# A change to a kernel

A Trainium2 kernel in raw Bass. Each change is traced through the code before it is run; then its result is given, and at the end why.

## The inputs

From the reference program:

~~~python
D_MODEL = 2048
BATCH = 1
SEQ = 512
DEPTH = 1
DEC_BATCH = 1
DEC_SEQ = 64
PAST_LEN = 1024
CHUNK = 64
N_HEADS = D_MODEL // 256
HEAD_DIM = 128
D_ATTN = N_HEADS * HEAD_DIM
D_CONV = D_MODEL // 2
CONV_WIDTH = 31
Q_BLOCK = 128
EPS = 1e-6
D_IN = 4 * D_ATTN + N_HEADS + 3 * D_CONV + 2 * D_MODEL
kernel_name = "fox_conformer_gated_hybrid_stream_step"
_drawn_inputs = setup_inputs
def setup_inputs(seed: int = 0) -> dict:
    key = jax.random.key(seed)
    ks = jax.random.split(key, 24)
    n = jax.random.normal
    D = D_MODEL
    return {
        "x_prompt": n(ks[0], (BATCH, SEQ, D), jnp.float32),
        "x_sample": n(ks[1], (DEC_BATCH, DEC_SEQ, D), jnp.float32),
        "c_prompt": n(ks[2], (BATCH, D), jnp.float32),
        "c_sample": n(ks[3], (DEC_BATCH, D), jnp.float32),
        "cache_k": n(ks[4], (DEPTH, DEC_BATCH, PAST_LEN, N_HEADS, HEAD_DIM), jnp.float32),
        "cache_v": n(ks[5], (DEPTH, DEC_BATCH, PAST_LEN, N_HEADS, HEAD_DIM), jnp.float32),
        "cache_logf": jax.nn.log_sigmoid(3.0 + 0.5 * n(ks[6], (DEPTH, DEC_BATCH, PAST_LEN, N_HEADS), jnp.float32)),
        "state_conv": 0.5 * n(ks[7], (DEPTH, DEC_BATCH, CONV_WIDTH - 1, D_CONV), jnp.float32),
        "w_ada": 0.3 * D ** -0.5 * n(ks[8], (DEPTH, D, 3 * D), jnp.float32),
        "b_ada": 0.02 * n(ks[9], (DEPTH, 3 * D), jnp.float32),
        "norm_g": 1.0 + 0.05 * n(ks[10], (DEPTH, D), jnp.float32),
        "w_in": D ** -0.5 * n(ks[11], (DEPTH, D, D_IN), jnp.float32),
        "b_f": 3.0 + 0.5 * n(ks[12], (DEPTH, N_HEADS), jnp.float32),
        "q_norm_g": 1.0 + 0.05 * n(ks[13], (DEPTH, HEAD_DIM), jnp.float32),
        "k_norm_g": 1.0 + 0.05 * n(ks[14], (DEPTH, HEAD_DIM), jnp.float32),
        "conv_w": CONV_WIDTH ** -0.5 * n(ks[15], (DEPTH, CONV_WIDTH, D_CONV), jnp.float32),
        "conv_b": 0.02 * n(ks[16], (DEPTH, D_CONV), jnp.float32),
        "conv_ln_g": 1.0 + 0.05 * n(ks[17], (DEPTH, D_CONV), jnp.float32),
        "conv_ln_b": 0.02 * n(ks[18], (DEPTH, D_CONV), jnp.float32),
        "w_oa": D_ATTN ** -0.5 * n(ks[19], (DEPTH, D_ATTN, D), jnp.float32),
        "w_ob": D_CONV ** -0.5 * n(ks[20], (DEPTH, D_CONV, D), jnp.float32),
        "w_out": D ** -0.5 * n(ks[21], (DEPTH, D, D), jnp.float32),
    }
def setup_inputs(seed=0):
    import zlib
    import numpy as np
    out = dict(_drawn_inputs(seed))
    spreads = {}
    factors = {'cache_k': 8.0,
     'cache_v': 8.0,
     'cache_logf': 8.0,
     'state_conv': 3.671,
     'q_norm_g': 8.0,
     'conv_b': 8.0,
     'conv_ln_g': 27.187,
     'conv_ln_b': 64.0}
    for name, (base, spread) in spreads.items():
        noise = np.random.default_rng([zlib.crc32(name.encode()), seed]).standard_normal(out[name].shape)
        drawn = base * np.exp(spread * noise) if base else spread * noise
        out[name] = __import__('jax').numpy.asarray(drawn.astype(out[name].dtype))
    for name, factor in factors.items():
        out[name] = (out[name] * factor).astype(out[name].dtype)
    return out
~~~

## The kernel

This version passes the check below. Parts that the changes do not touch are left out, as marked.

~~~python
from contextlib import ExitStack
import concourse.bass as bass
from concourse import mybir
F32 = mybir.dt.float32
F32R = mybir.dt.float32r
ACT = mybir.ActivationFunctionType
ALU = mybir.AluOpType
AX = mybir.AxisListType
P = 128
D = 2048
KT = D // P
NP = 512
NS = 64
T = NP + NS
HC = T // 2
H = 8
PAST = 1024
CT = PAST // P
QB = NP // P
# ... lines 20 to 28 left out
G_PAST = NP
G_NEW = NP + PAST
GW = NP + PAST + NS
UK = 8
UW = UK * P
RING = 4
LEAD = 3
AHEAD = 7
AK = 4
# ... lines 38 to 55 stand in the diff
    with ctx:
        top = [((nc.sbuf_base + 63) // 64) * 64]
        def room(nbytes):
            at = top[0]
            top[0] += (nbytes + 31) // 32 * 32
            return at
        def place(name, shape, at, dt=F32):
            return nc.alloc_sbuf_tensor_at(name, shape, dt, offset=at)
        def sb(name, shape, dt=F32):
            n = 4
            for s in shape[1:]:
                n *= s
            return place(name, shape, room(n), dt)
        TB = T * 4
# ... lines 70 to 72 left out
        ones = sb("ones", [P, P])
        ident = sb("ident", [P, P])
        upto = sb("upto", [P, P])
        after = sb("after", [P, P])
# ... lines 77 to 81 left out
        pick = sb("pick", [4, 2])
        ada_rows = sb("ada_rows", [4, AW])
        b_ada = sb("b_ada", [P, 3 * KT])
        norm_g = sb("norm_g", [P, KT])
        mod = sb("mod", [P, 2 * KT, 2])
        gate = sb("gate", [P, KT, 2])
# ... lines 88 to 96 stand in the diff
        logf = sb("logf", [P, 5, H])
        logf_past = sb("logf_past", [P, CT, H])
# ... lines 99 to 107 left out
        s_at = top[0]
        h_hi = place("h_hi", [P, KT, T], h_hi_at, F32R)
        h_lo = place("h_lo", [P, KT, T], h_lo_at, F32R)
        x_t = place("x_t", [P, KT, T], x_at)
        y_a = place("y_a", [P, H, T], x_at)
        cv = place("cv", [P, H + 1, T], x_at + H * TB)
        yb_hi = place("yb_hi", [P, H, T], h_hi_at, F32R)
        yb_lo = place("yb_lo", [P, H, T], h_hi_at + H * TB, F32R)
        mg_hi = place("mg_hi", [P, KT, T], h_lo_at, F32R)
        mg_lo = place("mg_lo", [P, KT, T], x_at, F32R)
# ... lines 118 to 123 stand in the diff
        vf = sb("vf", [P, T])
        sq = sb("sq", [P, T])
# ... lines 126 to 135 left out
        ext = sb("ext", [P, EXT])
        acc = sb("acc", [P, ACCW])
# ... lines 138 to 143 stand in the diff
        b_at = top[0]
        assert b_at + 4 * TB <= s_m_at
        mu = place("mu", [P, T], b_at)
# ... lines 147 to 157 left out
        ps = ctx.enter_context(nc.psum_tensor("ps", [P, 8, 512], F32))
        g_dram = nc.dram_tensor("g_scratch", [H, GW], F32, kind="Internal").ap()
        gb_dram = nc.dram_tensor("silu_gb_scratch", [H, P, T], F32, kind="Internal").ap()
        m_dram = nc.dram_tensor("sigmoid_m_scratch", [2 * KT, P, T], F32, kind="Internal").ap()
        def sem(name):
            return ctx.enter_context(nc.semaphore(name))
        const_in = sem("const_in")
# ... lines 165 to 167 left out
        zeroed = sem("zeroed")
        w_landed = [sem(f"w_landed{r}") for r in range(RING)]
        hi_ready, lo_ready, w_used = sem("hi_ready"), sem("lo_ready"), sem("w_used")
        tile_evac = sem("tile_evac")
        silu_c = sem("silu_c")
        sqx_ready, sqx_used = sem("sqx_ready"), sem("sqx_used")
# ... lines 174 to 183 stand in the diff
        qkn_ready, k_stored, v_stored = sem("qkn_ready"), sem("k_stored"), sem("v_stored")
        vt_done, vtok_ready = sem("vt_done"), sem("vtok_ready")
# ... lines 186 to 189 left out
        gb_stored, m_stored = sem("gb_stored"), sem("m_stored")
# ... lines 191 to 195 left out
        gb_landed = [sem(f"gb_landed{r}") for r in range(2)]
        yb_ready, ya_hi_ready, ya_lo_ready = sem("yb_ready"), sem("ya_hi_ready"), sem("ya_lo_ready")
        yb_hi_ready, yb_lo_ready = sem("yb_hi_ready"), sem("yb_lo_ready")
        m_landed = [sem(f"m_landed{r}") for r in range(2)]
        gate_ready = sem("gate_ready")
        merged, mg_hi_ready, mg_lo_ready = sem("merged"), sem("mg_hi_ready"), sem("mg_lo_ready")
        c_evac = sem("c_evac")
# ... lines 203 to 206 left out
        def banks(b):
            return ps[:, b:b + 2, 0:HC]
        def halves(ap):
            return ap.rearrange("p (c n) -> p c n", c=2)
        def uses(q):
            return 16 * (q + 1)
        block = ctx.enter_context(nc.Block())
# ... lines 214 to 220 stand in the diff
            for g in range(4):
# ... lines 222 to 227 stand in the diff
            with sp.Fori(0, KT) as g:
# ... lines 229 to 240 stand in the diff
                    load_unit(A0 + A_STEPS * i + u + AHEAD, (u + AHEAD) % RING)
                    if u == 0:
# ... lines 243 to 245 left out
                        sp.dma_start(g_b[:], g_dram[bass.ds(i, 1), :].to_broadcast([P, GW])).then_inc(g_landed, 16)
# ... lines 247 to 263 left out
                    if u == 15:
                        sp.wait_ge(tile_evac, 8 * i + 8)
                        sp.dma_start(gb_dram[i], s_gb[:]).then_inc(gb_stored, 16)
                sp.wait_ge(tile_evac, 8 * i + 9)
                sp.dma_start(m_dram[i], s_m[:]).then_inc(m_stored, 16)
            sp.wait_ge(gb_stored, 16 * H)
            def b_turn(t):
                for u in range(4):
                    sp.wait_ge(lo_ready, B0 + 4 * t + u + AHEAD - RING + 1)
# ... lines 273 to 287 stand in the diff
                for r in range(2):
                    sp.wait_ge(merged, 2 * t)
                    sp.dma_start(m_in[:, r, 0], m_dram[2 * t + r]).then_inc(m_landed[r], 16)
                    sp.dma_start(m_in[:, r, 1], m_dram[2 * t + r + KT]).then_inc(m_landed[r], 16)
                    for u in (2 * r, 2 * r + 1):
                        sp.wait_ge(lo_ready, C0 + 4 * t + u + AHEAD - RING + 1)
# ... lines 294 to 317 left out
        def _(pool):
# ... lines 319 to 331 left out
                               pattern=[[-1, P]], channel_multiplier=1).then_inc(masks_ready, 1)
# ... lines 333 to 338 stand in the diff
                pool.tensor_tensor(ch_sum[:], ch_sum[:], cv[:, i], ALU.add).then_inc(summed, 1)
            pool.wait_ge(centred, 1)
            pool.memset(sq_sum[:], 0.0).then_inc(sq_summed, 1)
            with pool.Fori(0, H) as i:
                pool.wait_ge(sqb_ready, i + 1)
                pool.wait_ge(sq_summed, i + 1)
# ... lines 345 to 351 stand in the diff
            c_hi = c_parts[:, 0:4 * KT].rearrange("p (k r) -> p k r", r=4)[:, :, 0:2]
            act.activation(c_hi, c_silu[:], ACT.Copy).then_inc(silu_c, 1)
            for k in range(KT):
# ... lines 355 to 358 left out
                act.activation(sq_x[:, k % 4], x_t[:, k], ACT.Square).then_inc(sqx_ready, 1)
            def hi(slot, use, prior=None):
                act.wait_ge(w_landed[slot], use)
                if prior is not None:
                    act.wait_ge(w_used, prior)
                act.activation(w_hi[:, slot], w_raw[:, slot], ACT.Copy).then_inc(hi_ready, 1)
            for n in range(LEAD):
                hi(n, uses(0))
# ... lines 367 to 386 stand in the diff
                    return act.activation(dst, banks(2 * (t % 2)), func)
                def norm_root(n, bank):
                    act.wait_ge(ss_done, 2 * i + n + 1)
                    act.wait_ge(qkn_ready, 2 * i + n)
                    act.activation(halves(rs[:]), banks(bank), ACT.Sqrt, scale=1.0 / P, bias=eps_c[:]).then_inc(std_ready, 1)
# ... lines 392 to 399 left out
                for u in range(A_STEPS):
# ... lines 401 to 444 left out
                    if u == 14:
                        act.wait_ge(gb_stored, 16 * i)
                        evac(6, halves(s_gb[:]), ACT.Silu).then_inc(tile_evac, 1)
                    if u == 15:
                        act.wait_ge(tr_done, 5 * i + 5)
# ... lines 450 to 456 stand in the diff
                    for u in (2 * r, 2 * r + 1):
# ... lines 458 to 490 stand in the diff
                for r in range(2):
                    for u in (2 * r, 2 * r + 1):
                        hi((u + LEAD) % RING, uses(C0 // 4 + t + (u + LEAD) // RING), C0 + 4 * t + u)
                    act.wait_ge(merged, 2 * t + r + 1)
                    act.activation(mg_hi[:, 2 * t + r], merge[:], ACT.Copy).then_inc(mg_hi_ready, 1)
            def gate_rows(t):
                act.wait_ge(w_used, D0 + D_STEPS * t + 5)
                act.activation(ada_rows[:], ps[0:4, X, 0:AW], ACT.Copy).then_inc(rows_ready, 1)
# ... lines 499 to 508 left out
        def _(dve):
            base, turn, per, k = [0], [None], [0], [0]
            def step(ins):
                ins.then_inc(chain, 1)
                k[0] += 1
                dve.wait_ge(chain, base[0] + k[0] if turn[0] is None else turn[0] * per[0] + base[0] + k[0])
            def enter(i, n):
                base[0], k[0] = base[0] + k[0], 0
                turn[0], per[0] = i, n
            def leave(turns, first=0):
# ... lines 519 to 524 stand in the diff
            c_part = c_parts[:, 0:4 * KT].rearrange("p (k r) -> p k r", r=4)
            dve.tensor_tensor(c_part[:, :, 2:4], c_silu[:], c_part[:, :, 0:2].bitcast(F32), ALU.subtract).then_inc(parts_ready, 1)
            def lo(ready, slot):
                dve.wait_ge(hi_ready, ready)
                dve.tensor_tensor(w_lo[:, slot], w_raw[:, slot], w_hi[:, slot].bitcast(F32), ALU.subtract).then_inc(lo_ready, 1)
            for n in range(LEAD):
# ... lines 531 to 562 stand in the diff
                    if w == 0:
                        step(dve.tensor_scalar(acc[:], ext[:, 0:ACCW], conv_w[:, 0:1], conv_w[:, W:W + 1], ALU.mult, ALU.add))
                    elif w < W - 1:
                        step(dve.scalar_tensor_tensor(out=acc[:], in0=ext[:, w:w + ACCW], scalar=conv_w[:, w:w + 1],
                                                      in1=acc[:], op0=ALU.mult, op1=ALU.add))
                    else:
                        for a0, n, c0 in ((0, NP, 0), (S_ST, NS, NP)):
                            dve.scalar_tensor_tensor(out=out[:, c0:c0 + n], in0=ext[:, w + a0:w + a0 + n],
                                                     scalar=conv_w[:, w:w + 1], in1=acc[:, a0:a0 + n],
                                                     op0=ALU.mult, op1=ALU.add).then_inc(conv_done, 1)
            CONV = [range(0, 4)] + [range(4 + 3 * j, 7 + 3 * j) for j in range(9)]
            CONV_STEPS = W - 1
# ... lines 575 to 581 stand in the diff
                    dve.wait_ge(std_ready, 2 * i + n + 1)
                    step(dve.reciprocal(rs[:], rs[:]))
                    dve.scalar_tensor_tensor(out=dst[:], in0=dst[:], scalar=qk_g[:, n:n + 1], in1=rs[:],
                                             op0=ALU.mult, op1=ALU.mult).then_inc(qkn_ready, 1)
# ... lines 586 to 642 left out
            def b_los(t, work=lambda r: None):
                for r in range(2):
                    for u in (2 * r, 2 * r + 1):
                        lo(B0 + 4 * t + u + LEAD + 1, (u + LEAD) % RING)
                    work(r)
# ... lines 648 to 655 stand in the diff
            dve.wait_ge(gb_stored, 16 * H)
# ... lines 657 to 683 stand in the diff
            with dve.Fori(0, KT // 2) as t:
                enter(t, 2)
                for r in range(2):
# ... lines 687 to 689 left out
                    bank = 4 * r
# ... lines 691 to 728 left out
                out_tile(KT // 2 - 1, r)
# ... lines 730 to 735 stand in the diff
                    mm = pe.matmul(ps[:, X + c, 0:HC], ones[:], sq_x[:, k % 4, c * HC:(c + 1) * HC], start=(k == 0), stop=(k == KT - 1))
                mm.then_inc(sqx_used, 1)
            def columns(slot, ready, k0, bank, start, stop):
                pe.wait_ge(hi_ready, ready)
                pe.wait_ge(lo_ready, ready)
                for kk in range(AK):
                    cs = c_parts[:, 4 * (k0 + kk):4 * (k0 + kk) + P]
                    for n, w in enumerate((w_hi, w_lo)):
# ... lines 744 to 761 stand in the diff
                for wp, xp in ((whi, xhi), (whi, xlo), (wlo, xhi)):
                    for c in range(2):
                        mm = pe.matmul(out[:, c], wp[:, kk * P:(kk + 1) * P], xp[:, c * HC:(c + 1) * HC],
# ... lines 765 to 767 left out
            def unit(ready, slot, bank, src, k0, start, stop):
                pe.wait_ge(hi_ready, ready)
                pe.wait_ge(lo_ready, ready)
                for kk in range(UK):
# ... lines 772 to 797 stand in the diff
                    pe.wait_ge(sq_ready, 2 * i + n + 1)
                    for c in range(2):
                        mm = pe.matmul(ps[:, bank + c, 0:HC], ones[:], sq[:, c * HC:(c + 1) * HC], start=True, stop=True)
                    mm.then_inc(ss_done, 1)
                def scores(n, bank, q, keys, evacuated):
                    pe.wait_ge(sc_evac, 7 * i + evacuated)
                    pe.matmul(ps[0:q.shape[1], bank, 0:keys.shape[1]], q, keys, start=True, stop=True).then_inc(sc_done, 1)
                def prompt_scores(b):
                    scores(b, X + b % 2, qn[:, P * b:P * (b + 1)], kn[:, 0:P * (b + 1)], max(b - 1, 0))
                def turn_probs(b):
# ... lines 808 to 810 left out
                    for j in range(b + 1):
                        mm = pe.transpose(ps[:, Z, P * j:P * (j + 1)], s_p[:, b % 2, P * j:P * (j + 1)], ident[:])
                    mm.then_inc(tr_done, 1)
                def values(b):
                    pe.wait_ge(pt_ready, 6 * i + b + 1)
                    pe.wait_ge(pv_evac, 5 * i + b)
                    for j in range(b + 1):
                        mm = pe.matmul(ps[:, V, 0:P], v_tok[:, j], p_t[:, j], start=(j == 0), stop=(j == b))
                    mm.then_inc(pv_done, 1)
                for u in range(A_STEPS):
                    t, half = divmod(u, 2)
                    if half == 0:
# ... lines 823 to 828 stand in the diff
                        square_sum(1, Z)
                    if u == 6:
                        pe.wait_ge(tile_evac, 8 * i + 4)
# ... lines 832 to 834 left out
                        pe.transpose(ps[0:NS, V, 0:P], vf[:, NP:T], ident[:]).then_inc(vt_done, 1)
# ... lines 836 to 863 left out
                    if u == 15:
# ... lines 865 to 869 left out
                        pe.matmul(ps[:, V, 0:NS], v_tok[0:NS, QB], pn_t[:], start=False, stop=True).then_inc(pv_done, 1)
            def b_turn(t):
                for u in range(4):
                    if u % 2 == 0:
                        pe.wait_ge(tile_evac, 8 * H + 2 * t + u // 2)
                    unit(B0 + 4 * t + u + 1, u, 2 * (u // 2), h_parts, UK * (u % 2), u % 2 == 0, u % 2 == 1)
            def column_sum(src, done):
# ... lines 877 to 893 stand in the diff
                for r in range(2):
# ... lines 895 to 900 stand in the diff
            merge_turn(0, first=True)
            with pe.Fori(1, KT // 2) as t:
                merge_turn(t)
            def out_turn(t, first=False):
                def part(u, r, half):
                    if half == 0 and not first:
                        pe.wait_ge(y_ready, 6 * t + 3 * r - 3)
                    unit(D0 + D_STEPS * t + u + 1, u % RING, 2 * r, (mg_hi, mg_lo), UK * half, half == 0, half == 1)
                def gate_part(u, k):
# ... lines 910 to 923 stand in the diff
def kernel(**inp):
    import numpy as np
# ... lines 926 to 937 left out
    ada = inp["w_ada"][0].reshape(KT // AK, AK, P, 3 * KT, P)[:, :, :, order + list(range(n_mod, 3 * KT))]
    ada = ada.reshape(KT // AK, AK, P, 3 * KT // 2, AW).transpose(3, 0, 2, 1, 4).reshape(3 * KT // 2, KT // AK, P, UW)
# ... lines 940 to 942 left out
    parts, at = {}, 0
    for name, n in (("q", DA), ("k", DA), ("v", DA), ("f", H), ("ga", DA), ("gl", DA), ("gg", DA), ("gb", DA), ("ma", D), ("mb", D)):
        parts[name] = w_in[:, at:at + n]
# ... lines 946 to 957 stand in the diff
        "c": c.T.reshape(KT, P, 2).transpose(1, 0, 2),
        "b_ada": np.concatenate([b_cols[:, order], b_cols[:, n_mod:]], 1),
# ... lines 960 to 966 stand in the diff
        "k_past": inp["cache_k"][0, 0].transpose(1, 2, 0),
        "v_past": inp["cache_v"][0, 0].reshape(CT, P, H, P).transpose(2, 1, 0, 3).reshape(H, P, PAST),
        "conv_w": np.concatenate([inp["conv_w"][0].T, inp["conv_b"][0][:, None]], 1).reshape(H, P, W + 1),
# ... lines 970 to 986 left out
    return tuple(np.ascontiguousarray(v) for v in (
        y[None, :NP], y[None, NP:],
        kv["k"][None, None, :NP], kv["v"][None, None, :NP],
        got["logf_p"].transpose(1, 0, 2).reshape(1, 1, NP, H), conv["conv_p"],
        kv["k"][None, None, NP:], kv["v"][None, None, NP:],
        got["logf_s"][None, None], conv["conv_s"]))
~~~

## The check

Each version is built for the chip and then run in the instruction-level simulator with its race detector on. The run must end, and the outputs must be finite and agree with the reference within bounds. A version can fail by a data race, a semaphore race, a deadlock, NaN or inf, wrong values, a read of memory that it has not written, or a refusal by the build. The simulator fills memory that was never written with NaN and refuses most reads of bytes that still belong to an earlier tile.

## Change 1, to the kernel above

~~~diff
--- before.py
+++ after.py
@@ -38,18 +38,26 @@
 AW = 2 * P
 A_TILES = 8
 A_STEPS = 2 * A_TILES
-B_TURNS = (2 * KT - H) // 2
+EARLY = 2
+EW = EARLY * P + H
+N_PRE = 4
+M_PRE = EARLY + N_PRE // 2
+B_TURNS = (2 * KT - H - M_PRE) // 2
 N_ADA = RING * KT
 N_A = H * A_STEPS
 N_B = 4 * B_TURNS
 N_C = 2 * KT
 D_STEPS = 8
 N_D = D_STEPS * KT // 2
-A0 = N_ADA
+PRE0 = N_ADA
+A0 = PRE0 + N_PRE
 B0 = A0 + N_A
 C0 = B0 + N_B
 D0 = C0 + N_C
 N_UNITS = D0 + N_D
+CENTRE_TURN = 2
+LN_TURN = CENTRE_TURN + H // 2
+assert B_TURNS == LN_TURN + H // 2
 X, Y, Z, V = 4, 5, 6, 7
 def build(nc, a, o):
     ctx = ExitStack()
@@ -88,9 +96,6 @@
         qk_g = sb("qk_g", [P, 2])
         ln_gb = sb("ln_gb", [P, H, 2])
         ln_cur = sb("ln_cur", [P, 2])
-        w_f = sb("w_f", [P, KT, H])
-        w_f_hi = sb("w_f_hi", [P, KT, H], F32R)
-        w_f_lo = sb("w_f_lo", [P, KT, H], F32R)
         b_f = sb("b_f", [P, 5, H])
         z_f = sb("z_f", [P, 5, H])
         e_f = sb("e_f", [P, 5, H])
@@ -118,6 +123,11 @@
         sq_x = place("sq_x", [P, 4, T], s_at)
         rstd_x = place("rstd_x", [P, T], s_at + 4 * TB)
         g_rows = place("g_rows", [H, GW], s_at + 5 * TB)
+        early_at = s_at + 5 * TB + 4 * GW
+        w_early = place("w_early", [P, KT, EW], early_at)
+        early_hi = place("early_hi", [P, EW + P - H], early_at + 4 * KT * EW, F32R)
+        early_lo = place("early_lo", [P, EW + P - H], early_at + 4 * KT * EW + 4 * (EW + P), F32R)
+        f_rows = place("f_rows", [H, T], early_at + 4 * KT * EW + 8 * (EW + P))
         g_b = sb("g_b", [P, GW])
         qn = sb("qn", [P, T])
         kn = sb("kn", [P, T])
@@ -138,6 +148,7 @@
         s_m_at = top[0]
         s_m = sb("s_m", [P, T])
         end_a = top[0]
+        assert early_at + 4 * KT * EW + 8 * (EW + P) + TB <= s_m_at
         top[0] = s_at
         ya_hi = sb("ya_hi", [P, H, T], F32R)
         ya_lo = sb("ya_lo", [P, H, T], F32R)
@@ -174,10 +185,13 @@
         rstdx_ready, rinv_ready = sem("rstdx_ready"), sem("rinv_ready")
         xn_ready = sem("xn_ready")
         mod_ready = sem("mod_ready")
-        parts_ready, pick_ready = sem("parts_ready"), sem("pick_ready")
+        parts_ready = sem("parts_ready")
         rows_ready, cols_done = sem("rows_ready"), sem("cols_done")
+        pick_ready = sem("pick_ready")
         h_ready, h_hi_ready, h_lo_ready = sem("h_ready"), sem("h_hi_ready"), sem("h_lo_ready")
-        wf_hi_ready, wf_lo_ready = sem("wf_hi_ready"), sem("wf_lo_ready")
+        early_landed, early_hi_ready, early_lo_ready, early_used = (sem(n) for n in ("early_landed", "early_hi_ready", "early_lo_ready", "early_used"))
+        f_rows_ready, f_turned, pre_evac = sem("f_rows_ready"), sem("f_turned"), sem("pre_evac")
+        gp_done = sem("gp_done")
         f_done, f_act, logf_ready, logf_stored = sem("f_done"), sem("f_act"), sem("logf_ready"), sem("logf_stored")
         g_done, g_rows_ready, g_stored, g_landed = sem("g_done"), sem("g_rows_ready"), sem("g_stored"), sem("g_landed")
         sq_ready, ss_done, std_ready = sem("sq_ready"), sem("ss_done"), sem("std_ready")
@@ -214,7 +228,7 @@
         @block.sync
         def _(sp):
             for dst, src in ((c_in, a["c"]), (b_ada, a["b_ada"]), (norm_g, a["norm_g"]), (qk_g, a["qk_g"]),
-                             (ln_gb, a["ln_gb"]), (w_f, a["w_f"]), (b_f, a["b_f"]), (logf_past, a["logf_past"])):
+                             (ln_gb, a["ln_gb"]), (b_f, a["b_f"]), (logf_past, a["logf_past"])):
                 sp.dma_start(dst[:], src).then_inc(const_in, 16)
             def load_unit(n, slot):
                 sp.dma_start(w_raw[:, slot], a["w"][n]).then_inc(w_landed[slot], 16)
@@ -222,6 +236,7 @@
                 sp.dma_start(x_t[:, 4 * g:4 * g + 4], a["x"][:, 4 * g:4 * g + 4]).then_inc(x_landed[g], 16)
             for n in range(RING):
                 load_unit(n, n)
+            sp.dma_start(w_early[:], a["w_early"]).then_inc(early_landed, 16)
             for n in range(RING, AHEAD):
                 sp.wait_ge(lo_ready, n - RING + 1)
                 load_unit(n, n % RING)
@@ -229,12 +244,22 @@
                 for u in range(4):
                     sp.wait_ge(lo_ready, 4 * g + u + AHEAD - RING + 1)
                     load_unit(4 * g + u + AHEAD, (u + AHEAD) % RING)
-            sp.wait_ge(logf_ready, 1)
-            sp.dma_start(o["logf_p"], logf[:, 0:QB]).then_inc(logf_stored, 16)
-            sp.dma_start(o["logf_s"], logf[NS:P, QB]).then_inc(logf_stored, 16)
+            def store_pre(k):
+                sp.wait_ge(pre_evac, k + 1)
+                sp.dma_start(m_dram[H + k], s_m[:]).then_inc(m_stored, 16)
+            for u in range(N_PRE):
+                sp.wait_ge(lo_ready, PRE0 + u + AHEAD - RING + 1)
+                load_unit(PRE0 + u + AHEAD, (u + AHEAD) % RING)
+                if u == 1:
+                    sp.wait_ge(logf_ready, 1)
+                    sp.dma_start(o["logf_p"], logf[:, 0:QB]).then_inc(logf_stored, 16)
+                    sp.dma_start(o["logf_s"], logf[NS:P, QB]).then_inc(logf_stored, 16)
+                if u >= 1:
+                    store_pre(u - 1)
             sp.wait_ge(g_rows_ready, 4)
             sp.dma_start(g_dram, g_rows[:]).then_inc(g_stored, 16)
             sp.wait_ge(g_stored, 16)
+            store_pre(M_PRE - 1)
             with sp.Fori(0, H) as i:
                 for u in range(A_STEPS):
                     sp.wait_ge(lo_ready, A0 + A_STEPS * i + u + AHEAD - RING + 1)
@@ -273,15 +298,14 @@
                     load_unit(B0 + 4 * t + u + AHEAD, (u + AHEAD) % RING)
                     if u % 2:
                         sp.wait_ge(tile_evac, 8 * H + 2 * t + u // 2 + 2)
-                        sp.dma_start(m_dram[2 * t + H + u // 2], s_m[:]).then_inc(m_stored, 16)
-            with sp.Fori(0, 7) as t:
+                        sp.dma_start(m_dram[2 * t + H + M_PRE + u // 2], s_m[:]).then_inc(m_stored, 16)
+            with sp.Fori(0, LN_TURN) as t:
                 b_turn(t)
-            with sp.Fori(0, 4) as t:
+            with sp.Fori(0, H // 2) as t:
                 for r in range(2):
                     sp.wait_ge(yb_ready, 2 * t)
                     sp.dma_start(gb_in[:, r], gb_dram[2 * t + r]).then_inc(gb_landed[r], 16)
-                b_turn(t + 7)
-            b_turn(11)
+                b_turn(t + LN_TURN)
             sp.wait_ge(m_stored, 16 * 2 * KT)
             sp.wait_ge(yb_lo_ready, H)
             with sp.Fori(0, KT // 2) as t:
@@ -333,6 +357,8 @@
             pool.wait_ge(rinv_ready, 1)
             with pool.Fori(0, KT) as i:
                 pool.tensor_tensor(x_t[:, i], x_t[:, i], rstd_x[:], ALU.mult).then_inc(xn_ready, 1)
+                pool.wait_ge(early_hi_ready, i + 1)
+                pool.tensor_tensor(early_lo[:, 0:EW], w_early[:, i], early_hi[:, 0:EW].bitcast(F32), ALU.subtract).then_inc(early_lo_ready, 1)
             with pool.Fori(0, H + 1) as i:
                 pool.wait_ge(conv_done, 2 * (i + 1))
                 pool.wait_ge(summed, i)
@@ -345,7 +371,7 @@
                 pool.tensor_tensor(sq_sum[:], sq_sum[:], sq_b[:], ALU.add).then_inc(sq_summed, 1)
         @block.scalar
         def _(act):
-            act.wait_ge(const_in, 16 * 8)
+            act.wait_ge(const_in, 16 * 7)
             act.activation(c_silu[:], c_in[:], ACT.Silu).then_inc(silu_c, 1)
             act.wait_ge(zeroed, 1)
             act.wait_ge(silu_c, 1)
@@ -367,20 +393,50 @@
             act.wait_ge(sqx_used, KT)
             act.wait_ge(masks_ready, 1)
             act.activation(halves(rstd_x[:]), banks(X), ACT.Sqrt, scale=1.0 / D, bias=eps_c[:]).then_inc(rstdx_ready, 1)
-            with act.Fori(0, KT) as g:
+            act.wait_ge(early_landed, 16)
+            act.wait_ge(zeroed, 3)
+            def ada_group(g, first=False, second=False):
                 for u in range(4):
-                    hi((u + LEAD) % RING, uses(g + (u + LEAD) // RING), 4 * g + u)
+                    hi((u + LEAD) % RING, uses(g + (u + LEAD) // RING), 4 * g + u if not (first and u == 0) else None)
+                    if u == 1 and not first:
+                        h_part(g - 1, first=second)
                 act.wait_ge(w_used, 4 * g + 4)
                 act.activation(ada_rows[:], ps[0:4, 0, 0:AW], ACT.Copy).then_inc(rows_ready, 1)
-                act.wait_ge(h_ready, 2 * g + 2)
-                act.activation(h_hi[:, g], x_t[:, g], ACT.Copy).then_inc(h_hi_ready, 1)
-            act.activation(w_f_hi[:], w_f[:], ACT.Copy).then_inc(wf_hi_ready, 1)
+            def h_part(k, first=False):
+                if not first:
+                    act.wait_ge(early_used, k)
+                act.activation(early_hi[:, 0:EW], w_early[:, k], ACT.Copy).then_inc(early_hi_ready, 1)
+                act.wait_ge(h_ready, 2 * k + 2)
+                act.activation(h_hi[:, k], x_t[:, k], ACT.Copy).then_inc(h_hi_ready, 1)
+            ada_group(0, first=True)
+            ada_group(1, second=True)
+            with act.Fori(2, KT) as g:
+                ada_group(g)
+            h_part(KT - 1)
+            def pre_hi(u):
+                hi((u + LEAD) % RING, uses((PRE0 + u + LEAD) // RING), PRE0 + u)
+            def pre_out(k, bank):
+                if k:
+                    act.wait_ge(m_stored, 16 * k)
+                act.activation(halves(s_m[:]), banks(bank), ACT.Sigmoid).then_inc(pre_evac, 1)
+            act.wait_ge(f_done, 1)
+            act.activation(halves(f_rows[:]), ps[0:H, 2:4, 0:HC], ACT.Copy).then_inc(f_rows_ready, 1)
+            pre_hi(0)
             act.wait_ge(tile_evac, 1)
             act.activation(e_f[:], z_f[:], ACT.Abs).then_inc(f_act, 1)
             act.wait_ge(f_act, 1)
             act.activation(e_f[:], e_f[:], ACT.Exp, scale=-1.0).then_inc(f_act, 1)
             act.wait_ge(f_act, 2)
             act.activation(e_f[:], e_f[:], ACT.Ln, bias=ones[:, 0:1]).then_inc(f_act, 1)
+            pre_hi(1)
+            act.wait_ge(early_used, KT)
+            pre_out(0, 4)
+            pre_hi(2)
+            pre_out(1, 6)
+            pre_out(2, 2)
+            pre_hi(3)
+            act.wait_ge(w_used, PRE0 + N_PRE)
+            pre_out(3, 4)
             act.wait_ge(g_stored, 16)
             with act.Fori(0, H) as i:
                 def evac(t, dst, func):
@@ -450,7 +506,7 @@
                         act.activation(ps_t[:].rearrange("p j q -> p (j q)"), ps[:, Z, :], ACT.Copy).then_inc(pt_ready, 1)
                         act.activation(pn_t[:], ps[0:NS, X, 0:NS], ACT.Copy).then_inc(pt_ready, 1)
                 act.wait_ge(w_used, A0 + A_STEPS * i + 16)
-                act.wait_ge(m_stored, 16 * i)
+                act.wait_ge(m_stored, 16 * (M_PRE + i))
                 evac(7, halves(s_m[:]), ACT.Sigmoid).then_inc(tile_evac, 1)
             def b_turn(t, work=lambda r: None):
                 for r in range(2):
@@ -458,33 +514,31 @@
                         hi((u + LEAD) % RING, uses(B0 // 4 + t + (u + LEAD) // RING), B0 + 4 * t + u)
                     work(r)
                     act.wait_ge(w_used, B0 + 4 * t + 2 * r + 2)
-                    act.wait_ge(m_stored, 16 * (H + 2 * t + r))
+                    act.wait_ge(m_stored, 16 * (H + M_PRE + 2 * t + r))
                     act.activation(halves(s_m[:]), banks(2 * r), ACT.Sigmoid).then_inc(tile_evac, 1)
-            with act.Fori(0, 2) as t:
+            with act.Fori(0, CENTRE_TURN) as t:
                 b_turn(t)
             act.wait_ge(pv_evac, 5 * H)
             act.wait_ge(k_stored, 16 * H)
             act.wait_ge(v_stored, 16 * H)
             act.wait_ge(gb_stored, 16 * H)
             act.wait_ge(conv_done, 2 * (H + 1))
-            with act.Fori(2, 6) as t:
+            with act.Fori(CENTRE_TURN, LN_TURN) as t:
                 def squares(r):
-                    c = 2 * (t - 2) + r
+                    c = 2 * (t - CENTRE_TURN) + r
                     act.activation(ya_hi[:, c], y_a[:, c], ACT.Copy).then_inc(ya_hi_ready, 1)
                     act.wait_ge(centred, c + 2)
                     act.wait_ge(sq_summed, c + 1)
                     act.activation(sq_b[:], cv[:, c + 1], ACT.Square).then_inc(sqb_ready, 1)
                 b_turn(t, squares)
-            b_turn(6)
             act.wait_ge(var_done, 1)
             act.activation(halves(rstd[:]), banks(X), ACT.Sqrt, scale=1.0 / (H * P), bias=eps_c[:]).then_inc(rstd_ready, 1)
-            with act.Fori(7, 11) as t:
+            with act.Fori(LN_TURN, B_TURNS) as t:
                 def silus(r):
-                    c = 2 * (t - 7) + r
+                    c = 2 * (t - LN_TURN) + r
                     act.wait_ge(scaled, c + 1)
                     act.activation(cv[:, c + 1], cv[:, c + 1], ACT.Silu, scale=ln_cur[:, 0:1], bias=ln_cur[:, 1:2]).then_inc(ln_silu, 1)
                 b_turn(t, silus)
-            b_turn(11)
             with act.Fori(0, H) as c:
                 act.activation(yb_hi[:, c], cv[:, c + 1], ACT.Copy).then_inc(yb_hi_ready, 1)
             with act.Fori(0, KT // 2) as t:
@@ -519,6 +573,8 @@
                 assert k[0] == per[0], (k[0], per[0])
                 base[0], k[0], turn[0] = base[0] + turns * per[0], 0, None
             dve.memset(c_parts[:].bitcast(F32), 0.0).then_inc(zeroed, 1)
+            dve.memset(early_hi[:].bitcast(F32), 0.0).then_inc(zeroed, 1)
+            dve.memset(early_lo[:].bitcast(F32), 0.0).then_inc(zeroed, 1)
             dve.wait_ge(masks_ready, 1)
             dve.tensor_tensor(pick[:], ident[0:4, 0:2], ident[0:4, 2:4], ALU.add).then_inc(pick_ready, 1)
             dve.wait_ge(silu_c, 2)
@@ -531,32 +587,50 @@
                 lo(n + 1, n)
             dve.wait_ge(rstdx_ready, 1)
             dve.reciprocal(rstd_x[:], rstd_x[:]).then_inc(rinv_ready, 1)
-            with dve.Fori(0, KT) as g:
-                enter(g, 1)
+            dve.wait_ge(gp_done, 1)
+            for bank, at in ((6, G_PAST), (7, G_PAST + 512)):
+                dve.tensor_copy(g_rows[:, at:at + 512], ps[0:H, bank, :]).then_inc(g_rows_ready, 1)
+            def h_tile(k):
+                m = 2 * k
+                dve.wait_ge(cols_done, k + 1)
+                dve.tensor_scalar(mod[:, m], ps[:, 1, 0:2], b_ada[:, bass.ds(m, 1)], None, ALU.add).then_inc(mod_ready, 1)
+                step(dve.tensor_scalar(mod[:, m + 1], ps[:, 1, 2:4], b_ada[:, bass.ds(m + 1, 1)], 1.0, ALU.add, ALU.add))
+                dve.tensor_scalar(mod[:, m + 1], mod[:, m + 1], norm_g[:, bass.ds(k, 1)], None, ALU.mult).then_inc(mod_ready, 1)
+                dve.wait_ge(mod_ready, m + 2)
+                dve.wait_ge(xn_ready, k + 1)
+                for lo_, hi_, s in ((0, NP, 0), (NP, T, 1)):
+                    dve.tensor_scalar(x_t[:, k, lo_:hi_], x_t[:, k, lo_:hi_], mod[:, m + 1, s:s + 1],
+                                      mod[:, m, s:s + 1], ALU.mult, ALU.add).then_inc(h_ready, 1)
+            def h_low(k):
+                dve.wait_ge(h_hi_ready, k + 1)
+                dve.tensor_tensor(h_lo[:, k], x_t[:, k], h_hi[:, k].bitcast(F32), ALU.subtract).then_inc(h_lo_ready, 1)
+            def ada_los(g, work=False):
                 for u in range(4):
                     lo(4 * g + u + LEAD + 1, (u + LEAD) % RING)
-                m = 2 * g
-                dve.wait_ge(cols_done, g + 1)
-                dve.tensor_scalar(mod[:, m], ps[:, Z, 0:2], b_ada[:, bass.ds(m, 1)], None, ALU.add).then_inc(mod_ready, 1)
-                step(dve.tensor_scalar(mod[:, m + 1], ps[:, Z, 2:4], b_ada[:, bass.ds(m + 1, 1)], 1.0, ALU.add, ALU.add))
-                dve.tensor_scalar(mod[:, m + 1], mod[:, m + 1], norm_g[:, bass.ds(g, 1)], None, ALU.mult).then_inc(mod_ready, 1)
-                dve.wait_ge(mod_ready, m + 2)
-                dve.wait_ge(xn_ready, g + 1)
-                for lo_, hi_, s in ((0, NP, 0), (NP, T, 1)):
-                    dve.tensor_scalar(x_t[:, g, lo_:hi_], x_t[:, g, lo_:hi_], mod[:, m + 1, s:s + 1],
-                                      mod[:, m, s:s + 1], ALU.mult, ALU.add).then_inc(h_ready, 1)
-                dve.wait_ge(h_hi_ready, g + 1)
-                dve.tensor_tensor(h_lo[:, g], x_t[:, g], h_hi[:, g].bitcast(F32), ALU.subtract).then_inc(h_lo_ready, 1)
-                leave(KT)
-            dve.wait_ge(wf_hi_ready, 1)
-            dve.tensor_tensor(w_f_lo[:], w_f[:], w_f_hi[:].bitcast(F32), ALU.subtract).then_inc(wf_lo_ready, 1)
-            dve.wait_ge(f_done, 1)
-            dve.tensor_tensor(z_f[:], ps[:, 0, 0:5 * H].rearrange("p (t h) -> p t h", h=H), b_f[:], ALU.add).then_inc(tile_evac, 1)
+                    if work and u == 1:
+                        h_tile(g - 1)
+                if work:
+                    h_low(g - 1)
+            ada_los(0)
+            with dve.Fori(1, KT) as g:
+                enter(g - 1, 1)
+                ada_los(g, True)
+                leave(KT - 1)
+            h_tile(KT - 1)
+            h_low(KT - 1)
+            def pre_lo(u):
+                lo(PRE0 + u + LEAD + 1, (u + LEAD) % RING)
+            pre_lo(0)
+            dve.wait_ge(f_turned, 1)
+            dve.tensor_tensor(z_f[:], ps[:, 1, 0:5 * H].rearrange("p (t h) -> p t h", h=H), b_f[:], ALU.add).then_inc(tile_evac, 1)
             dve.wait_ge(f_act, 3)
             dve.scalar_tensor_tensor(out=logf[:], in0=z_f[:], scalar=0.0, in1=e_f[:], op0=ALU.min, op1=ALU.subtract).then_inc(logf_ready, 1)
+            pre_lo(1)
             dve.wait_ge(g_done, 1)
-            for bank, at, n, sign in ((X, 0, NP, -1.0), (Y, G_PAST, 512, 1.0), (Z, G_PAST + 512, 512, 1.0), (V, G_NEW, NS, -1.0)):
-                dve.tensor_scalar(g_rows[:, at:at + n], ps[0:H, bank, 0:n], sign, None, ALU.mult).then_inc(g_rows_ready, 1)
+            for bank, at, n in ((0, 0, NP), (1, G_NEW, NS)):
+                dve.tensor_scalar(g_rows[:, at:at + n], ps[0:H, bank, 0:n], -1.0, None, ALU.mult).then_inc(g_rows_ready, 1)
+            pre_lo(2)
+            pre_lo(3)
             dve.wait_ge(g_stored, 16)
             def conv_step(taps, out):
                 for w in taps:
@@ -575,7 +649,7 @@
             dve.memset(ext[:], 0.0).then_inc(zeroed, 1)
             dve.memset(conv_w[:], 0.0).then_inc(zeroed, 1)
             dve.memset(s_s[NS:P, 0:P], 0.0).then_inc(zeroed, 1)
-            dve.wait_ge(zeroed, 4)
+            dve.wait_ge(zeroed, 6)
             with dve.Fori(0, H) as i:
                 enter(i, CONV_STEPS + 2 + 2 * 5)
                 def normed(n, dst):
@@ -648,8 +722,8 @@
             dve.wait_ge(u_ready, 2 * H)
             dve.wait_ge(cw_landed, 32 * H)
             conv_of = [range(0, 8), range(8, 16), range(16, 24), range(24, 31)]
-            b_los(0, lambda r: conv_step(conv_of[r], cv[:, H]))
-            b_los(1, lambda r: conv_step(conv_of[2 + r], cv[:, H]))
+            for t in range(CENTRE_TURN):
+                b_los(t, lambda r: conv_step(conv_of[2 * t + r], cv[:, H]))
             dve.wait_ge(mean_done, 1)
             dve.wait_ge(k_stored, 16 * H)
             dve.wait_ge(v_stored, 16 * H)
@@ -657,27 +731,25 @@
             dve.wait_ge(c_stored, 32 * H)
             dve.tensor_scalar(halves(mu[:]), banks(X), 1.0 / (H * P), None, ALU.mult).then_inc(centred, 1)
             dve.wait_ge(centred, 1)
-            with dve.Fori(2, 6) as t:
+            with dve.Fori(CENTRE_TURN, LN_TURN) as t:
                 def centre(r):
-                    c = 2 * (t - 2) + r
+                    c = 2 * (t - CENTRE_TURN) + r
                     dve.tensor_tensor(cv[:, c + 1], cv[:, c + 1], mu[:], ALU.subtract).then_inc(centred, 1)
                     dve.wait_ge(ya_hi_ready, c + 1)
                     dve.tensor_tensor(ya_lo[:, c], y_a[:, c], ya_hi[:, c].bitcast(F32), ALU.subtract).then_inc(ya_lo_ready, 1)
                 b_los(t, centre)
-            b_los(6)
             dve.wait_ge(rstd_ready, 1)
             step(dve.reciprocal(rstd[:], rstd[:]))
-            with dve.Fori(7, 11) as t:
+            with dve.Fori(LN_TURN, B_TURNS) as t:
                 def scale_c(r):
-                    c = 2 * (t - 7) + r
+                    c = 2 * (t - LN_TURN) + r
                     dve.tensor_copy(ln_cur[:], ln_gb[:, c]).then_inc(lncur_ready, 1)
                     dve.wait_ge(lncur_ready, c + 1)
                     dve.tensor_tensor(cv[:, c + 1], cv[:, c + 1], rstd[:], ALU.mult).then_inc(scaled, 1)
                     dve.wait_ge(ln_silu, c + 1)
-                    dve.wait_ge(gb_landed[r], 16 * (t - 6))
+                    dve.wait_ge(gb_landed[r], 16 * (t - LN_TURN + 1))
                     dve.tensor_tensor(cv[:, c + 1], cv[:, c + 1], gb_in[:, r], ALU.mult).then_inc(yb_ready, 1)
                 b_los(t, scale_c)
-            b_los(11)
             with dve.Fori(0, H) as c:
                 dve.wait_ge(yb_hi_ready, c + 1)
                 dve.tensor_tensor(yb_lo[:, c], cv[:, c + 1], yb_hi[:, c].bitcast(F32), ALU.subtract).then_inc(yb_lo_ready, 1)
@@ -730,6 +802,12 @@
         @block.tensor
         def _(pe):
             pe.wait_ge(masks_ready, 4)
+            pe.wait_ge(const_in, 16 * 7)
+            for tt in range(CT):
+                for t2 in range(tt, CT):
+                    mm = pe.matmul(ps[0:H, 6 + tt // 4, P * (tt % 4):P * (tt % 4 + 1)], logf_past[:, t2], ones[:] if t2 > tt else after[:],
+                                   start=(t2 == tt), stop=(t2 == CT - 1))
+            mm.then_inc(gp_done, 1)
             for k in range(KT):
                 pe.wait_ge(sqx_ready, k + 1)
                 for c in range(2):
@@ -744,18 +822,11 @@
                         mm = pe.matmul(ps[:, bank, 0:AW], cs, w[:, slot, AW * kk:AW * (kk + 1)],
                                        start=(start and kk == 0 and n == 0), stop=(stop and kk == AK - 1 and n == 1))
                 mm.then_inc(w_used, 1)
-            def to_columns(group):
+            def to_columns(group, bank):
                 pe.wait_ge(rows_ready, group + 1)
                 for m in range(2):
-                    mm = pe.matmul(ps[:, Z, 2 * m:2 * m + 2], ada_rows[:, P * m:P * (m + 1)], pick[:], start=True, stop=True)
+                    mm = pe.matmul(ps[:, bank, 2 * m:2 * m + 2], ada_rows[:, P * m:P * (m + 1)], pick[:], start=True, stop=True)
                 mm.then_inc(cols_done, 1)
-            pe.wait_ge(parts_ready, 1)
-            pe.wait_ge(pick_ready, 1)
-            with pe.Fori(0, KT) as g:
-                for u in range(4):
-                    columns(u, 4 * g + u + 1, AK * u, 0, u == 0, u == 3)
-                pe.wait_ge(mod_ready, 2 * g)
-                to_columns(g)
             def three(out, w, kk, parts, start, stop):
                 (whi, wlo), (xhi, xlo) = w, parts
                 n = 0
@@ -772,26 +843,54 @@
                     mm = three(banks(bank), (w_hi[:, slot], w_lo[:, slot]), kk, (src[0][:, k0 + kk], src[1][:, k0 + kk]),
                                start and kk == 0, stop and kk == UK - 1)
                 mm.then_inc(w_used, 1)
-            pe.wait_ge(h_lo_ready, KT)
-            pe.wait_ge(wf_lo_ready, 1)
-            pe.wait_ge(mod_ready, 2 * KT)
+            def early_products(k, first=False, last=False):
+                pe.wait_ge(h_lo_ready, k + 1)
+                pe.wait_ge(early_lo_ready, k + 1)
+                for n, at in enumerate((EARLY * P, 0, P)):
+                    for m, (wp, xp) in enumerate(((early_hi, h_hi), (early_hi, h_lo), (early_lo, h_hi))):
+                        for c in range(2):
+                            mm = pe.matmul(ps[:, 2 + 2 * n + c, 0:HC], wp[:, at:at + P], xp[:, k, c * HC:(c + 1) * HC],
+                                           start=(first and m == 0), stop=(last and m == 2))
+                    if last and n == 0:
+                        mm.then_inc(f_done, 1)
+                mm.then_inc(early_used, 1)
+            pe.wait_ge(parts_ready, 1)
+            pe.wait_ge(pick_ready, 1)
+            pe.wait_ge(g_rows_ready, 2)
+            def ada_group(g, turned=True, k=None, first=False):
+                if turned:
+                    pe.wait_ge(rows_ready, g)
+                for u in range(4):
+                    columns(u, 4 * g + u + 1, AK * u, 0, u == 0, u == 3)
+                    if u == 1 and turned:
+                        to_columns(g - 1, 1)
+                if k is not None:
+                    early_products(k, first)
+            ada_group(0, turned=False)
+            ada_group(1)
+            ada_group(2, k=0, first=True)
+            with pe.Fori(3, KT) as g:
+                ada_group(g, k=g - 2)
+            to_columns(KT - 1, 1)
+            early_products(KT - 2)
+            early_products(KT - 1, last=True)
+            pe.wait_ge(f_rows_ready, 1)
             for tt in range(5):
                 at = P * tt if tt < QB else T - P
-                for k in range(KT):
-                    for n, (x_, w_) in enumerate(((h_hi, w_f_hi), (h_lo, w_f_hi), (h_hi, w_f_lo))):
-                        mm = pe.matmul(ps[:, 0, H * tt:H * (tt + 1)], x_[:, k, at:at + P], w_[:, k],
-                                       start=(k == 0 and n == 0), stop=(k == KT - 1 and n == 2))
-            mm.then_inc(f_done, 1)
+                mm = pe.transpose(ps[:, 1, H * tt:H * (tt + 1)], f_rows[:, at:at + P], ident[0:H, 0:H])
+            mm.then_inc(f_turned, 1)
+            unit(PRE0 + 1, 0, 2, (h_hi, h_lo), 0, True, False)
             pe.wait_ge(logf_ready, 1)
             for tt in range(QB):
                 for t2 in range(tt + 1):
-                    pe.matmul(ps[0:H, X, P * tt:P * (tt + 1)], logf[:, t2], ones[:] if t2 < tt else upto[:], start=(t2 == 0), stop=(t2 == tt))
-            for tt in range(CT):
-                for t2 in range(tt, CT):
-                    pe.matmul(ps[0:H, Y + tt // 4, P * (tt % 4):P * (tt % 4 + 1)], logf_past[:, t2], ones[:] if t2 > tt else after[:],
-                              start=(t2 == tt), stop=(t2 == CT - 1))
-            pe.matmul(ps[0:H, V, 0:NS], logf[NS:P, QB], upto[NS:P, NS:P], start=True, stop=True).then_inc(g_done, 1)
+                    pe.matmul(ps[0:H, 0, P * tt:P * (tt + 1)], logf[:, t2], ones[:] if t2 < tt else upto[:], start=(t2 == 0), stop=(t2 == tt))
+            pe.matmul(ps[0:H, 1, 0:NS], logf[NS:P, QB], upto[NS:P, NS:P], start=True, stop=True).then_inc(g_done, 1)
+            unit(PRE0 + 2, 1, 2, (h_hi, h_lo), UK, False, True)
+            pe.wait_ge(pre_evac, 1)
+            unit(PRE0 + 3, 2, 4, (h_hi, h_lo), 0, True, False)
+            unit(PRE0 + 4, 3, 4, (h_hi, h_lo), UK, False, True)
             pe.wait_ge(g_rows_ready, 4)
+            pe.wait_ge(pre_evac, 3)
             h_parts = (h_hi, h_lo)
             with pe.Fori(0, H) as i:
                 def square_sum(n, bank):
@@ -823,6 +922,7 @@
                         pe.wait_ge(tile_evac, 8 * i + t)
                     unit(A0 + A_STEPS * i + u + 1, u % RING, 2 * (t % 2), h_parts, UK * half, half == 0, half == 1)
                     if u == 2:
+                        pe.wait_ge(pre_evac, M_PRE)
                         pe.wait_ge(pv_evac, 5 * i)
                         square_sum(0, X)
                     if u == 4:
@@ -877,17 +977,17 @@
                 for c in range(2):
                     mm = pe.matmul(ps[:, X + c, 0:HC], ones[:], src[:, c * HC:(c + 1) * HC], start=True, stop=True)
                 mm.then_inc(done, 1)
-            with pe.Fori(0, 2) as t:
+            with pe.Fori(0, CENTRE_TURN) as t:
                 b_turn(t)
             pe.wait_ge(summed, H + 1)
             column_sum(ch_sum, mean_done)
-            with pe.Fori(2, 7) as t:
+            with pe.Fori(CENTRE_TURN, LN_TURN) as t:
                 b_turn(t)
             pe.wait_ge(sq_summed, H + 1)
             column_sum(sq_sum, var_done)
-            with pe.Fori(7, B_TURNS) as t:
+            with pe.Fori(LN_TURN, B_TURNS) as t:
                 b_turn(t)
-            pe.wait_ge(tile_evac, 8 * H + 2 * B_TURNS + 1)
+            pe.wait_ge(tile_evac, 8 * H + 2 * B_TURNS)
             pe.wait_ge(ya_lo_ready, H)
             pe.wait_ge(rstd_ready, 1)
             def merge_turn(t, first=False):
@@ -895,6 +995,8 @@
                     if not first:
                         pe.wait_ge(merged, 2 * t + r - 1)
                     unit(C0 + 4 * t + 2 * r + 1, 2 * r, 4 * r, (ya_hi, ya_lo), 0, True, True)
+                    if first and r == 0:
+                        pe.wait_ge(tile_evac, 8 * H + 2 * B_TURNS + 1)
                     if first:
                         pe.wait_ge(yb_lo_ready, H)
                     unit(C0 + 4 * t + 2 * r + 2, 2 * r + 1, 4 * r + 2, (yb_hi, yb_lo), 0, True, True)
@@ -910,14 +1012,18 @@
                     columns(u % RING, D0 + D_STEPS * t + u + 1, AK * k, X, k == 0, k == 3)
                 gate_part(0, 0)
                 gate_part(1, 1)
+                if first:
+                    pe.wait_ge(mg_lo_ready, UK)
                 part(2, 0, 0)
                 gate_part(3, 2)
                 gate_part(4, 3)
+                if first:
+                    pe.wait_ge(mg_lo_ready, KT)
                 part(5, 0, 1)
-                to_columns(KT + t)
+                to_columns(KT + t, Z)
                 part(6, 1, 0)
                 part(7, 1, 1)
-            pe.wait_ge(mg_lo_ready, KT)
+            pe.wait_ge(c_evac, KT)
             out_turn(0, first=True)
             with pe.Fori(1, KT // 2) as t:
                 out_turn(t)
@@ -946,12 +1052,14 @@
         at += n
     u = {n: units(p).reshape(-1, 2, P, UW) for n, p in parts.items() if n != "f"}
     turns = np.stack([u[n][:H] for n in ("q", "k", "v", "ga", "gl", "gg", "gb", "ma")], 1).reshape(-1, P, UW)
-    rest = np.concatenate([u["ma"][H:], u["mb"]], 0).reshape(-1, P, UW)
+    rest = np.concatenate([u["ma"][H:], u["mb"]], 0)
+    pre, rest = rest[EARLY:M_PRE].reshape(-1, P, UW), rest[M_PRE:].reshape(-1, P, UW)
+    early = np.concatenate([parts["ma"][:, H * P:(H + EARLY) * P], parts["f"]], 1)
     w_o = np.stack([units(inp["w_oa"][0]), units(inp["w_ob"][0])], 1).reshape(-1, P, UW)
     w_out = units(inp["w_out"][0]).reshape(KT // 2, 4, P, UW)
     gate = ada[KT:]
     last = np.stack([gate[:, 0], gate[:, 1], w_out[:, 0], gate[:, 2], gate[:, 3], w_out[:, 1], w_out[:, 2], w_out[:, 3]], 1)
-    stream = np.concatenate([ada[:KT].reshape(-1, P, UW), turns, rest, w_o, last.reshape(-1, P, UW)], 0)
+    stream = np.concatenate([ada[:KT].reshape(-1, P, UW), pre, turns, rest, w_o, last.reshape(-1, P, UW)], 0)
     arrays = {
         "x": xt.transpose(1, 0, 2),
         "xt": xt,
@@ -960,7 +1068,7 @@
         "norm_g": cols(inp["norm_g"][0]),
         "qk_g": np.stack([inp["q_norm_g"][0], inp["k_norm_g"][0]], 1),
         "ln_gb": np.stack([cols(inp["conv_ln_g"][0]), cols(inp["conv_ln_b"][0])], 2),
-        "w_f": parts["f"].reshape(KT, P, H).transpose(1, 0, 2),
+        "w_early": early.reshape(KT, P, EW).transpose(1, 0, 2),
         "b_f": np.broadcast_to(inp["b_f"][0], (P, 5, H)),
         "logf_past": inp["cache_logf"][0, 0].reshape(CT, P, H).transpose(1, 0, 2),
         "w": stream,
~~~

### Trace

1. Hunks in order.
- Constants: `N_PRE=4`, `M_PRE=4`, `B_TURNS=10`, `PRE0=64`, `A0=68`, `LN_TURN=6`; the assert reads 10 = 6+4.
- Buffers: `w_f*` go; `w_early`, `early_hi`, `early_lo`, `f_rows` are overlaid at `s_at`.
- Semaphores: `early_*`, `f_rows_ready`, `f_turned`, `pre_evac`, `gp_done`.
- SP: seven constants, the `w_early` load, `store_pre`, shorter B loops.
- Pool: `early_lo`. ACT: `h_part` one group late, `pre_hi`, `pre_out`.
- DVE: two memsets, early `g_rows` copies from banks 6,7, `h_tile`/`h_low` delayed, `pre_lo`.
- PE: past sums first, `early_products` in banks 2 to 7, columns in bank 1, four PRE units, later waits relaxed.
- Host: `pre`, `w_early`.

2. Space. The overlay ends at 11520 (5·TB) + 6400 + 16896 + 3136 + 2304 = 40256 bytes past `s_at`. The kept assert `b_at + 4 * TB <= s_m_at`, with `ya_hi` and `ya_lo` (18432 each) ahead of it, already requires `s_m_at - s_at` to be at least 46080. The new assert holds and `s_m` is not overlapped.

3. Zero tails. `early_hi[:, 256:384]` is the f operand; columns 264 on come only from the DVE memset. ACT waits `zeroed, 3` before its first write, Pool waits `early_hi_ready`, PE waits `early_lo_ready`. DVE produces all `zeroed` increments in order; the total of six matches `wait_ge(zeroed, 6)`. The constant list has seven DMAs and both printed waits use 16*7.

4. Past sums. PE writes banks 6,7 before the square sums in 4,5; DVE copies after `gp_done`. Could `early_products` overwrite bank 6 early? PE waits `g_rows_ready, 2` before group 0. Banks 4,5 were read by the ACT Sqrt; `h_lo_ready` descends from `rstdx_ready`.

5. The removed wait `mod_ready, 2*g`. `to_columns(g-1, 1)` overwrites bank 1, which DVE read in `h_tile(g-2)`. Is that ordered? `to_columns(g-1)` waits `rows_ready, g`. ACT raises that at the end of group g-1, whose `h_part(g-2)` waited `h_ready` 2(g-2)+2, raised after `mod` was consumed. At g=2: `rows_ready` 2 follows `h_part(0)`, which waited `h_ready` 2. After the loop: `rows_ready` 16 follows `h_part(14)`, `h_ready` 30. Ordered in every trip. `ada_rows` is rewritten for g after `w_used` 4g+4, which PE reaches after `to_columns(g-1)`; the Trainium skill says matmuls complete in program order. Bank 0 is protected by `rows_ready, g` at the group's start.

6. Is there a cycle in group g=k+1? ACT issues hi for units 4k+7 and 4k+8, then waits `early_used, k`. PE needs units up to 4k+7 (available), `rows_ready` k+1 (given in group k), `h_lo_ready` k (end of `ada_los(k)`) and `early_lo_ready` k, then finishes `early_products(k-1)`. ACT converts `w_early[:, k]` and waits `h_ready` 2k+2; DVE has `hi_ready` 4k+9, `cols_done` k+1 and `xn_ready` k+1, the last issued by Pool before its own wait for `early_hi_ready` k+1. It advances. At k=15 the pieces after the loops give `early_products(14)`, `h_part(15)`, `h_tile(15)`, `early_products(15)`: no cycle.

7. Single-buffered `early_hi`/`early_lo`. ACT rewrites after `early_used, k`, when PE has read slice k-1, and PE had waited for Pool's read. Pool rewrites `early_lo` only after the new `early_hi_ready`. The accumulation starts at k=0, m=0; each bank holds one group, so `first_mm` destroys nothing.

8. The f path. `f_done` rides on the bank 2,3 products; ACT copies rows 0:8 while PE writes 4 to 7. The transposes are [8,128] by an 8x8 identity into bank 1, whose last DVE read precedes `h_lo_ready` 16. `z_f` reads after `f_turned`. PRE unit 1 overwrites banks 2,3 after `f_rows_ready`. The new-token sum writes bank 1 after `logf_ready`, later than the `z_f` read.

9. PRE with numbers. `pre_hi(0..3)` are units 67..70 with priors 64..67; `uses(16)` = 272 is the 17th load of slot 3. `pre_out(0,4)` follows `early_used` 16; PRE unit 3 into bank 4 waits `pre_evac, 1`. Does `pre_out(2,2)` read finished sums? `pre_hi(2)` waited `w_used` 66, the second unit. `pre_out(3,4)` waits 68. SP: u=1 needs `lo_ready` 69, stores k=0; u=2 needs 70, stores k=1; u=3 needs 71, stores k=2. `pre_lo(3)` gives 71 after `pre_hi(3)`, which waits `w_used` 67; ACT then waits `m_stored` 48. SP next stores `g_rows` and k=3. One store is in flight at a time, so `m_stored` values are unambiguous.

10. Entry to A. Banks 0,1 are free by `g_rows_ready, 4`, 2,3 by `pre_evac, 3`, 4,5 by `pre_evac, M_PRE` at u=2, 6,7 by the earlier `pre_out(1)`. DVE's `memset(ext[:])` may overlay the early buffers; it follows `g_done`, after every PE read of them. SP's `g_b` load follows `g_stored`.

11. B. Stores total 4+8+20 = 32, matching `16 * 2 * KT`. After turn 5 the second column sum waits `sq_summed` 9, which needs `squares` c=7 in that same ACT turn. No cycle. `gb_landed` at t=6 is 16. The `gb_in` load now comes one turn earlier; its placement is left out. ACT's turn-5 evacuation, which SP waits for, follows `centred` 9, the last read of `mu`.

12. Merge. `tile_evac` totals 1+64+20 = 85. The wait at 84 frees banks 0,1; 85 is waited before bank 2. `yb_hi` over `h_hi` follows `w_used` B0+40.

13. Output. `wait_ge(c_evac, KT)` replaces `mg_lo_ready, KT`; is bank 4 then free? The increments of `c_evac` are left out. `enter(t, 2)` allows one chained step per r, consistent with one `c_evac` per r. Part 2 reads tiles 0..7 after `mg_lo_ready, 8`; part 5 reads 8..15 after 16.

14. Host and chain. `early` is ma tiles 8,9 plus f; `pre` is tiles 10,11; the rest starts at 12, matching rows H+k and H+M_PRE+. `h_tile` has one step, `leave(KT - 1)` covers 15 turns, and the final tile adds the sixteenth.

15. No fault was found. The riskiest access is the reuse of bank 1 without the `mod_ready` wait, closed by ACT's `h_ready` wait ahead of `rows_ready`. Remaining doubt lies in the unseen `c_evac` increments and `gb_in` placement. The forecast is a pass.

Verdict before the run: it passes the check (chance of passing: 85 in 100).

### Result

The version failed with a data race.

~~~text
RaceCondition: Single-core race (core 0)
READ(cv_85) without proper synchronization with prior op WRITE(cv_85) which is DVE instruction #1024, but this READ is only synchronized with DVE instructions through #1023.
Prior Instruction I-2414 : DVE TensorTensor wait:S[gb_landed1]>=R[DVE_tmp_2383] out=[dt.float32@cv_85_set:R[DVE_tmp_2410][[5184, 128], [1, 576]]] in=[dt.float32@cv_85_set:R[DVE_tmp_2410][[5184, 128], [1, 576]], dt.float32@gb_in_121_set+576:[[1152, 128], [1, 576]]] op=AluOpType.mult  update:S[yb_ready]++1
Current Instruction I-1498 : ACT Activation out=[dt.float32r@yb_hi_86_set:R[Activation_tmp_1496][[4608, 128], [1, 576]]] in=[dt.float32@cv_85_set:R[Activation_tmp_1490][[5184, 128], [1, 576]], 0, 1, 0] func=ActivationFunctionType.Copy  update:S[yb_hi_ready]++1
~~~

## Trying a fix

The message sets the ACT copy into `yb_hi`, I-1498, against DVE instruction #1024, I-2414, the in-place product by `gb_in` that waits on `gb_landed1`. The read is ordered only through #1023. ACT's last links to DVE in turn 9 include `scaled` 8, raised before the product for c=7, and `w_used` B0+40, which needs `lo_ready` B0+40, raised by the first `lo` of that DVE turn. The product for c=7 follows both, so tile `cv[:, 8]` is exposed; tiles up to c=6 are ordered by `scaled` 8. Deleting ACT's closing `b_turn(11)` set this off: its `w_used` waits reached DVE work behind the last product. The repair must supply that edge. `yb_ready` counts exactly these products, so ACT waits for H before the copies. The `yb_lo` loop is then covered through `yb_hi_ready`, and no other printed place shows the same slip.

~~~diff
--- before.py
+++ after.py
@@ -540,4 +540,5 @@
                     act.activation(cv[:, c + 1], cv[:, c + 1], ACT.Silu, scale=ln_cur[:, 0:1], bias=ln_cur[:, 1:2]).then_inc(ln_silu, 1)
                 b_turn(t, silus)
+            act.wait_ge(yb_ready, H)
             with act.Fori(0, H) as c:
                 act.activation(yb_hi[:, c], cv[:, c + 1], ACT.Copy).then_inc(yb_hi_ready, 1)
~~~

Each of the eight products raises `yb_ready` once, so the wait for H covers c=7. It cannot block: ACT has already given `ln_silu` 8 and the `hi_ready` values of turn 9, and SP's last `gb_in` load needs only `yb_ready` 6. The remaining risk lies later, where this race may have hidden another: the earlier start of the output product on `c_evac`, whose increments are left out. By count that wait looks sound. Chance of passing: 85 in 100.

The patched version passed the check.

The run confirms that waiting for all eight products removes the reported race and that no further fault stops the check; the patched version was not run on a chip. The patch orders slightly more than needed: the copies of tiles 0 to 6 were already safe, yet now wait for the last product too, as they did in the original. The forecast's "By count that wait looks sound" guesses at the left-out `c_evac` increments.

## Why change 1 failed

The rule: a copy on one engine needs a completion wait that reaches its source's final write on another. It comes from the code and the message; the Trainium skill's overview also says engines synchronize only through semaphores. In the original, `b_turn(11)` waited `w_used` B0+48, which needs `lo_ready` B0+48, raised by the first `lo` subtraction of `b_los(11)`, issued after the last multiply. On a chip, no wait of ACT would keep it from copying tile 7 before a late multiply. `yb_lo`, taken from the final `cv`, would compensate in part, so the damage may be lost precision (not run).

The trace in hindsight. Step 11 went wrong. It counted stores, `sq_summed`, `gb_landed` and `mu`, but passed over the removed ACT `b_turn(11)` and DVE `b_los(11)` and never listed the waits that went with them. Step 12 then checked `yb_hi` only for the bytes it overwrites, "`yb_hi` over `h_hi` follows `w_used` B0+40", and assumed its source `cv[:, c + 1]` was final.

Step 15 put the remaining doubt in `c_evac` and `gb_in`, and its forecast of a pass was wrong. Steps 11 and 15 also call the placement of the `gb_in` load left out or unseen, but the diff prints it: the load stands ahead of `b_turn(t + LN_TURN)`, after the wait for `yb_ready` 2t. Other recounted numbers hold: 40256 bytes in step 2, `zeroed` 6 in step 3 and `tile_evac` 85 in step 12. The patched version leaves all of them as they were.

To carry over. When a trailing pipeline turn is removed, recompute which producer instruction the last remaining wait reaches, and check that every later read on that engine is still ordered after its source's final write, not just that its destination is free.
